# A change to a kernel

A Trainium2 kernel in Tile. Each change is traced through the code before it is run; then its result is given, and at the end why.

## The inputs

From the reference program:

~~~python
D_MODEL = 1024
BATCH = 1
SEQ = 256
DEPTH = 2
EPS = 1e-6
HEAD_DIM = 64
ATTN_PATTERNS = ((128, 1), (512, 4), (2048, 16))
N_ATTN_GROUPS = 3
HEADS_PER_GROUP = 8
N_ATTN_HEADS = N_ATTN_GROUPS * HEADS_PER_GROUP
ATTN_WIDTH = N_ATTN_HEADS * HEAD_DIM
ATTN_OUT_WIDTH = HEADS_PER_GROUP * HEAD_DIM
ROPE_THETA = 10000.0
SSD_WIDTH = 2 * D_MODEL
SSD_HEAD_DIM = 64
SSD_HEADS = SSD_WIDTH // SSD_HEAD_DIM
SSD_GROUPS = 8
SSD_HEADS_PER_GROUP = SSD_HEADS // SSD_GROUPS
SSD_STATE = 128
SSD_CHUNK = 128
SSD_CONV = 4
SSD_XBC_WIDTH = SSD_WIDTH + 2 * SSD_GROUPS * SSD_STATE
LRU_BLOCKS = 16
LRU_BLOCK_WIDTH = 80
LRU_WIDTH = LRU_BLOCKS * LRU_BLOCK_WIDTH
LRU_CONV = 4
LRU_C = 8.0
N_BRANCHES = 3
IN_SPLITS = (ATTN_WIDTH, ATTN_WIDTH, ATTN_WIDTH, SSD_WIDTH, SSD_XBC_WIDTH, SSD_HEADS,
             LRU_WIDTH, LRU_WIDTH, N_BRANCHES * D_MODEL)
IN_COLS = sum(IN_SPLITS)
MOE_GROUPS = 4
EXPERTS_PER_GROUP = 8
N_EXPERTS = MOE_GROUPS * EXPERTS_PER_GROUP
TOP_K = 2
~~~

The reference program's inputs, by name, type and shape:

~~~text
x: float32 [1, 256, 1024]
c: float32 [1, 1024]
positions: int32 [1, 256]
ada_w: float32 [2, 1024, 6144]
ada_b: float32 [2, 6144]
norm1_g: float32 [2, 1024]
norm2_g: float32 [2, 1024]
w_in: float32 [2, 1024, 16416]
ssd_conv_w: float32 [2, 4, 4096]
ssd_conv_b: float32 [2, 4096]
ssd_dt_bias: float32 [2, 32]
ssd_a_log: float32 [2, 32]
ssd_d: float32 [2, 32]
ssd_norm_g: float32 [2, 2048]
lru_conv_w: float32 [2, 4, 1280]
lru_conv_b: float32 [2, 1280]
lru_w_r: float32 [2, 16, 80, 80]
lru_b_r: float32 [2, 1280]
lru_w_i: float32 [2, 16, 80, 80]
lru_b_i: float32 [2, 1280]
lru_lambda: float32 [2, 1280]
w_br_attn: float32 [2, 512, 1024]
w_br_ssd: float32 [2, 2048, 1024]
w_br_lru: float32 [2, 1280, 1024]
w_out: float32 [2, 1024, 1024]
router_wg: float32 [2, 1024, 4]
router_bg: float32 [2, 4]
router_we: float32 [2, 1024, 4, 8]
router_be: float32 [2, 4, 8]
exp_w_gate: float32 [2, 32, 1024, 512]
exp_w_up: float32 [2, 32, 1024, 512]
exp_w_down: float32 [2, 32, 512, 1024]
final_g: float32 [1024]
~~~

## The kernel

This version passes the check below. Parts that the changes do not touch are left out, as marked.

~~~python
import math
from collections import deque
from contextlib import ExitStack, nullcontext
import numpy as np
import concourse.bass as bass
import concourse.tile as tile
from concourse import mybir
F32 = mybir.dt.float32
F32R = mybir.dt.float32r
I32 = mybir.dt.int32
AF = mybir.ActivationFunctionType
OP = mybir.AluOpType
AX = mybir.AxisListType
DEPTH = 2
EPS = 1e-6
NEG = -1e30
CAP = 64
N_PAGES, N_HALF = 42, 11
DENSE, BRANCH, OUT, MOE = (4, 8), (99, 9), (99, 4), (99, 0)
IF_AT, MOE_IF, MOE_CLAIM, MOE_LAST = 8, 6, 7, 3
LEAD, OUT_LEAD = 4, 3
Q0, K0, V0, Z0, X0, DT0, LG0, LX0, MG0 = 0, 1536, 3072, 4608, 6656, 10752, 10784, 12064, 13344
def _chunks():
    ch = []
    def put(kind, i, c0, n=512):
        ch.append((kind, i, [(c0, c0 + n)]))
# ... lines 27 to 51 left out
CHUNKS = _chunks()
CHUNK_W = [sum(hi - lo for lo, hi in pieces) for _, _, pieces in CHUNKS]
CHUNK_AT = [1024 * sum(CHUNK_W[:i]) for i in range(len(CHUNKS) + 1)]
def _straddles(i):
    return 0 < i < 10 and (128 * i) % 80 != 0
LRU_B = [0]
for _i in range(10):
    LRU_B.append(LRU_B[-1] + (4 if _straddles(_i) else 2))
_COLS = {}
# ... lines 61 to 65 left out
NCOL = _nc
MODC = _COLS["cw"][0]
_CONST = {}
# ... lines 69 to 71 left out
    def put(name, a):
        off = sum(p.shape[1] for p in parts)
        _CONST[name] = (off, off + a.shape[1])
        parts.append(np.ascontiguousarray(a, dtype=np.float32))
# ... lines 76 to 93 left out
CONSTS = _consts()
EARLY = _CONST["mask"][0]
def bc(ap, shape):
    return ap.to_broadcast(shape)
class Pages:
    def __init__(self, pool, n):
        self.pool, self.n, self.live, self.on_free = pool, n, 0, None
    def get(self, shape, dtype, name):
        assert self.live < self.n, name
        self.live += 1
        return self.pool.tile(shape, dtype, name=name, tag="page")
    def free(self, n=1):
        self.live -= n
        if self.on_free:
            self.on_free()
class Ring:
    def __init__(self, nc, pages, loads):
        self.nc, self.pages, self.loads = nc, pages, deque(loads)
        self.ready = deque()
        self.reserve = 0
        self.ahead = 8
        pages.on_free = self.pump
        self.on = False
    def start(self):
        self.on = True
        self.pump()
    def pump(self):
        while self.on and self.loads and len(self.ready) < self.ahead and self.pages.live < self.pages.n - self.reserve:
            self.issue()
    def issue(self):
        shape, src = self.loads.popleft()
        t = self.pages.get(shape, F32, "w")
        self.last = self.nc.sync.dma_start(t, src).ins
        self.ready.append(t)
    def take(self):
        if not self.ready:
            self.issue()
        t = self.ready.popleft()
        self.pump()
        return t
class Side:
    def __init__(self):
        self.clock, self.threads = 0, []
    def add(self, gen):
        self.threads.append([self.clock, gen])
    def tick(self, most=3):
        self.clock += 1
        n = 0
        for t in list(self.threads):
            if n >= most:
                break
            if t[0] <= self.clock:
                n += 1
                try:
                    t[0] = self.clock + next(t[1])
                except StopIteration:
                    self.threads.remove(t)
    def drain(self, keep=0):
        while len(self.threads) > keep:
            self.tick(99)
def trunk(tc, a, out):
    nc = tc.nc
    ctx = ExitStack()
    with ctx:
        cpool = ctx.enter_context(tc.tile_pool(name="const", bufs=1))
        small = ctx.enter_context(tc.tile_pool(name="small", bufs=1))
        ppool = ctx.enter_context(tc.tile_pool(name="pages", bufs=N_PAGES))
        psum = ctx.enter_context(tc.tile_pool(name="ps", bufs=1, space=bass.MemoryType.PSUM))
        Trunk(tc, nc, a, out, cpool, small, ppool, psum).run()
class Trunk:
    def __init__(self, tc, nc, a, out, cpool, small, ppool, psum):
        self.tc, self.nc, self.a, self.out = tc, nc, a, out
        self.cpool, self.small, self.psum = cpool, small, psum
        self.pages = Pages(ppool, N_PAGES)
        self.side = Side()
        self.table_op = None
    def const(self, name):
        lo, hi = _CONST[name]
        return self.cn[:, lo:hi]
    def col(self, l, name):
        lo, hi = _COLS[name]
        if lo < MODC:
            return self.modc[:, l, lo:hi]
        assert l == self.cols_of
        return self.cols[:, lo - MODC:hi - MODC]
    def k(self, shape, name, bufs=2, dtype=F32):
        return self.small.tile(shape, dtype, name=name, tag=name, bufs=bufs)
    def half(self, shape, name, dtype=F32):
        return self.small.tile(shape, dtype, name=name, tag="half", bufs=N_HALF)
    def warm(self, f, after):
        t = self.k([128, 1], "warm", 1)
        self.act(t, after, f, scale=0.0)
    def pm(self):
        t = self.psum.tile([128, 512], F32, name="pm", tag="pm", bufs=4)
        return t
    def ps(self):
        t = self.psum.tile([128, 512], F32, name="pside", tag="pside", bufs=4)
        return t
    def after(self, ins):
        return self.tc.issue_after(ins) if ins else nullcontext()
    def mm(self, o, l, r, start=True, stop=True):
        return self.nc.tensor.matmul(o, l, r, start=start, stop=stop, skip_group_check=True)
    def mm3(self, o, lh, ll, rh, rl, start, stop):
        self.mm(o, lh, rh, start, False)
        self.mm(o, lh, rl, False, False)
        self.mm(o, ll, rh, False, stop)
    def tr(self, o, i):
        self.nc.tensor.transpose(o, i, self.ident)
    def act(self, o, i, f, chain=False, **kw):
        if not chain and f in (AF.Copy, AF.Identity, AF.Square):
            self.nc.scalar.activation(out=o, in_=i, func=f, **kw)
            return
        with self.after(self.table_op):
            self.table_op = self.nc.scalar.activation(out=o, in_=i, func=f, **kw).ins
    def copy(self, o, i):
        self.nc.scalar.activation(out=o, in_=i, func=AF.Copy)
    def tt(self, o, x, y, op):
        self.nc.vector.tensor_tensor(out=o, in0=x, in1=y, op=op)
    def ts(self, o, x, s1, op0, s2=None, op1=None):
        if op1 is None:
            self.nc.vector.tensor_scalar(o, x, s1, None, op0=op0)
        else:
            self.nc.vector.tensor_scalar(o, x, s1, s2, op0=op0, op1=op1)
    def stt(self, o, x, s, y, op0, op1):
        self.nc.vector.scalar_tensor_tensor(out=o, in0=x, scalar=s, in1=y, op0=op0, op1=op1)
    def rmax(self, o, x):
        self.nc.vector.tensor_reduce(out=o, in_=x, axis=AX.X, op=OP.max)
    def rsum(self, o, x):
        self.nc.vector.tensor_reduce(out=o, in_=x, axis=AX.X, op=OP.add)
    def split_act(self, hi, lo, src):
        self.copy(hi, src)
        self.tt(lo, src, hi.bitcast(F32), OP.subtract)
    def run(self):
        nc, a = self.nc, self.a
        self.cn = self.cpool.tile([128, CONSTS.shape[1]], F32, name="cn")
        self.modc = self.cpool.tile([128, DEPTH, MODC], F32, name="modc")
        self.x = [self.pages.get([128, 1024], F32, f"x{b}") for b in range(2)]
        cT = self.cpool.tile([128, 8], F32, name="cT")
        pos = self.cpool.tile([128, 2], I32, name="pos")
        nc.scalar.dma_start(cT, a["c"])
        for b in range(2):
            nc.scalar.dma_start(self.x[b], a["x"][b * 128:(b + 1) * 128])
        nc.scalar.dma_start(self.modc, a["modc"])
        nc.scalar.dma_start(self.cn[:, 0:EARLY], a["consts"][:, 0:EARLY])
        nc.gpsimd.dma_start(pos, a["positions"])
        self.load_cols(0)
        self.ident = self.const("ident")
        self.eps = self.cpool.tile([128, 1], F32, name="eps")
        nc.vector.memset(self.eps, EPS)
        self.ler = self.cpool.tile([128, 128], F32R, name="ler")
        self.oner = self.cpool.tile([128, 1], F32R, name="oner")
        self.gtr = self.cpool.tile([128, 128], F32R, name="gtr")
        self.acol = [self.cpool.tile([128, 32], F32, name=f"acol{l}") for l in range(DEPTH)]
        ca = self.k([128, 8], "ca", 1)
        self.act(ca, cT, AF.Silu)
        self.c32 = self.cpool.tile([128, 8, 32], F32, name="c32")
        self.ca = ca
        jobs = self.jobs = [self.layer_jobs(l) for l in range(DEPTH)]
        loads = []
        for l in range(DEPTH):
            for phase in jobs[l]:
                loads += [j.loads[q] for j, q in phase if q is not None]
            loads += self.expert_loads(l)
        self.ring = Ring(nc, self.pages, loads)
        self.dense_claim()
        self.ring.reserve, self.ring.ahead = 6, 99
        self.ring.start()
        with self.after(self.ring.last):
            nc.sync.dma_start(self.cn[:, EARLY:], a["consts"][:, EARLY:])
# ... lines 263 to 266 left out
    def load_cols(self, l):
        self.cols = self.k([128, NCOL - MODC], "cols", 1)
        self.rows = self.k([128, 100], "rows", 1)
        self.nc.gpsimd.dma_start(self.cols, self.a["cols"][l])
        self.nc.gpsimd.dma_start(self.rows, self.a["rows"][l])
        self.cols_of = l
    def rope_tables(self, pos):
        nc = self.nc
        pf = self.k([128, 2], "pf", 1)
        nc.vector.tensor_copy(pf, pos)
        self.cos = self.cpool.tile([128, 2, 32], F32, name="cos")
        self.sin = self.cpool.tile([128, 2, 32], F32, name="sin")
        self.nsin = self.cpool.tile([128, 2, 32], F32, name="nsin")
        t = self.half([128, 2, 2, 32], "ang")
        ang, kk = t[:, 0], t[:, 1]
        for b in range(2):
            self.ts(ang[:, b], self.const("freq"), pf[:, b:b + 1], OP.mult)
        big = 12582912.0
        self.ts(kk, ang, 1.0 / (2 * math.pi), OP.mult, big, OP.add)
        self.ts(kk, kk, big, OP.subtract)
        c1 = 6.28125
        c2 = 0.0019350051879882812
        c3 = 2 * math.pi - c1 - c2
        for c in (c1, c2, c3):
            self.stt(ang, kk, -c, ang, OP.mult, OP.add)
        self.ts(ang, ang, math.pi - 1e-6, OP.min, -(math.pi - 1e-6), OP.max)
        self.act(self.sin, ang, AF.Sin)
        self.stt(kk, ang, -1.0, ang, OP.mult, OP.max)
        self.ts(kk, kk, -1.0, OP.mult, math.pi / 2, OP.add)
        self.act(self.cos, kk, AF.Sin)
        self.ts(self.nsin, self.sin, -1.0, OP.mult)
    def ada_job(self, l, n, kind, i):
        return Job(self, "ada", [([128, 2, 512], self.a["ada_w"][l, n, q]) for q in range(4)], (l, n, kind, i))
    def gate_page(self, l, i):
        g = self.gate[l, i] = self.pages.get([128, 1024], F32, "gate")
        src = self.a["ada_b"][l:l + 1, (2 + 3 * i) * 1024:(3 + 3 * i) * 1024]
        self.nc.gpsimd.dma_start(g, bass.AP(tensor=src.tensor, offset=src.offset, ap=[[0, 128], [1, 1024]]))
    def spread(self, p, row, start=True):
        self.mm(p, self.const("le")[0:1], row, start, True)
    def ada_finish(self, job):
# ... lines 307 to 322 left out
        bias = {0: "bsc1", 8: "bsh1", 16: "bsc2", 24: "bsh2"}[i - i % 8]
        b = self.col(l, bias)[:, i % 8:i % 8 + 4]
        self.tt(o, p[:, 0:4], b, OP.add)
        if i < 8 or 16 <= i < 24:
            g = self.col(l, "n1" if i < 8 else "n2")[:, i % 8:i % 8 + 4]
            self.stt(o, o, 1.0, g, OP.add, OP.mult)
    def rstd(self, o, ss, n):
        self.act(o, ss, AF.Sqrt, scale=1.0 / n, bias=self.eps)
        self.nc.vector.reciprocal(o, o)
    def square(self, b, n, ss, junk):
        self.act(junk, self.x[b][:, 512 * n:512 * n + 512], AF.Square, accum_out=ss[:, n:n + 1])
        if n == 0:
            self.ts(ss[:, 0:1], ss[:, 0:1], 1.0 / 1024, OP.mult, EPS, OP.add)
    def rms(self, ss):
        r = self.k([128, 1], "rs", 4)
        self.act(r, ss[:, 1:2], AF.Sqrt, scale=1.0 / 1024, bias=ss[:, 0:1])
        self.nc.vector.reciprocal(r, r)
        return r
    def norm(self, b, junk):
        ss = self.k([128, 2], "ss", 4)
        for n in range(2):
            self.square(b, n, ss, junk[:, 512 * n:512 * n + 512])
        return self.rms(ss)
    def dense_claim(self):
        self.hT, self.hh, self.hl = [[self.pages.get([128, 4, 256], d, n) for h in range(2)]
                                     for n, d in (("hT", F32), ("hh", F32R), ("hl", F32R))]
    def dense_norm(self, l):
        self.dg = []
        for b in range(2):
            d = self.half([128, 128], "dg")
            self.ts(d, self.ident, self.norm(b, self.hh[b].rearrange("p k t -> p (k t)")), OP.mult)
            self.dg.append(d)
    def dense_x(self, h):
        for kp in (2 * h, 2 * h + 1):
            p = self.ps().rearrange("p (k t) -> p k t", k=2)
            for k in range(2):
                kc = 2 * kp + k
                for b in range(2):
                    self.mm(p[:, k, b * 128:(b + 1) * 128], self.x[b][:, kc * 128:(kc + 1) * 128], self.dg[b])
            self.dense_xT[kp] = p
    def dense_T(self, l, h):
        for i in range(2):
            s = slice(2 * i, 2 * i + 2)
            self.modulate(l, 0, 2 * h + i, self.dense_xT[2 * h + i])
            self.split_act(self.hh[h][:, s], self.hl[h][:, s], self.hT[h][:, s])
            self.prepare_to(2 * h + i + 1 if l else i + 1)
        self.pages.free()
    def modulate(self, l, which, kp, p):
        gs = self.acol[l][:, 16 * which:16 * which + 8]
        sh = self.acol[l][:, 16 * which + 8:16 * which + 16]
        for k in range(2):
            kc = 2 * kp + k
            o = self.hT[kc // 4][:, kc % 4]
            if k:
                self.act(o, p[:, k], AF.Identity, scale=gs[:, kc:kc + 1], bias=sh[:, kc:kc + 1])
            else:
                self.ts(o, p[:, k], gs[:, kc:kc + 1], OP.mult, sh[:, kc:kc + 1], OP.add)
    def x_T(self, kp, xn):
        p = self.ps().rearrange("p (k t) -> p k t", k=2)
        for k in range(2):
            kc = 2 * kp + k
            for b in range(2):
                self.tr(p[:, k, b * 128:(b + 1) * 128], xn[b][:, kc * 128:(kc + 1) * 128])
        return p
    def router_start(self, l):
        gs, sh = self.acol[l][:, 16:24], self.acol[l][:, 24:32]
        wr = self.k([128, 8, 36], "wr", 1)
        self.nc.gpsimd.dma_start(wr, self.a["w_router"][l])
        yield 1
        p = self.ps()
        for kc in range(8):
            self.mm(p[:, 0:36], bc(sh[:, kc:kc + 1], [128, 128]), wr[:, kc], kc == 0, kc == 7)
        self.rbias = self.k([128, 36], "rbias", 1)
        self.tt(self.rbias, p[:, 0:36], self.rows[:, 64:100], OP.add)
        self.tt(wr, wr, bc(gs[:, :, None], [128, 8, 36]), OP.mult)
        self.wr = wr
    def logits(self, n):
        if n == 0:
            self.lbank = self.pm()
        for kp in (2 * n, 2 * n + 1):
            p = self.x_T(kp, self.x)
            o = self.half([128, 2, 256], "xT")
            self.copy(o[:, 0], p[:, 0])
            self.nc.vector.tensor_copy(o[:, 1], p[:, 1])
            for k in range(2):
                kc = 2 * kp + k
                for b in range(2):
                    self.mm(self.lbank[:, b * 36:b * 36 + 36], o[:, k, b * 128:(b + 1) * 128], self.wr[:, kc], kc + b == 0, kc == 7)
    def layer_jobs(self, l):
# ... lines 412 to 418 left out
        for ci, (kind, i, _) in enumerate(CHUNKS):
# ... lines 420 to 424 left out
            if kind == "m":
                n, b = i
                lo, hi = {1: (0, 8), 0: (8, 10), 2: (10, 15)}[b]
                main.append(Job(self, "branch", [([128, 2, 512], a["w_br"][l, n, q]) for q in range(lo, hi)], (l, n, b)))
            if kind == "lg" and i == 1:
                main.append(Job(self, "lru", [([128, LRU_B[2 * q + 2] - LRU_B[2 * q], 128],
                                               a["lru_w"][l][:, LRU_B[2 * q]:LRU_B[2 * q + 2]]) for q in range(5)], (l,)))
            if ci >= (2, 0)[l] and extra:
                main.append(extra.pop(0))
            if kind in ("lx", "lxg", "lg") and gates:
                main.append(gates.pop(0))
        assert not extra and not gates
        loads = []
        for h in range(2):
            for n in range(2):
                loads += [([128, 2, 512], a["w_out"][l, n, 2 * h + q]) for q in range(2)]
        main.append(Job(self, "out", loads, (l,)))
        seq = [(j, q) for j in main for q in range(len(j.loads))]
        if l:
            return [seq]
        c = [[(j, q) for q in range(4)] for j in [self.ada_job(0, n, "c", i) for i, n in ((0, 2), (8, 0), (4, 3), (12, 1))]]
        B, C, X = ([(j, q) for q in range(4)] for j in (main[0], main[1], main[2]))
        return [c[0] + c[1][:3] + [(lambda: self.dense_x(0), None)] + c[1][3:],
                B[:2] + C[:1] + c[2] + c[3][:1] + [(lambda: self.dense_x(1), None)] + c[3][1:] + C[1:2] + X[:2],
                B[2:] + C[2:] + X[2:] + seq[12:]]
    def first_part(self, phases):
        l = 0
        self.dense_norm(l)
        self.nc.vector.tensor_copy(self.c32, bc(self.ca[:, :, None], [128, 8, 32]))
        self.rope_tables(self.pos_in)
        self.nc.vector.tensor_copy(self.ler, self.const("le"))
        self.nc.vector.tensor_copy(self.gtr, self.const("gt"))
        self.nc.vector.tensor_copy(self.oner, self.const("ones"))
        self.begin(phases[0])
        self.go_on()
        self.ring.ahead, self.ring.reserve = DENSE
        self.begin(phases[1], 0)
        self.dense_T(l, 0)
        self.go_on()
    def layer(self, l, phases):
        self.l = l
        self.dense_xT = {}
        self.layer_start(l)
        if l == 0:
            self.gate = {}
            E = mybir.EngineType
            with self.tc.manual_schedule(engines={E.PE, E.Activation, E.DVE, E.Pool}):
                self.first_part(phases)
        else:
            self.dense_norm(l)
            for h in range(2):
                self.dense_x(h)
        if l == 0:
            self.begin(phases[-1], 0)
        self.ring.ahead, self.ring.reserve = DENSE
        for h in range(1 - l, 2):
            self.dense_T(l, h)
        self.go_on()
        self.moe(l)
    def begin(self, jobs, lead=LEAD):
        self.seq, self.split_to = jobs, 0
        self.prepare_to(lead)
    def prepare_to(self, n):
        while self.split_to < min(n, len(self.seq)):
            j, q = self.seq[self.split_to]
            if q is not None:
                j.prepare(q)
            self.split_to += 1
    def go_on(self):
        pend = None
        for i, (j, q) in enumerate(self.seq):
            if q is None:
                j()
                continue
            if q == 0 and j.kind == "tok" and j.arg[1] == "m" and j.arg[2][1] != 1:
                self.ring.ahead, self.ring.reserve = BRANCH
            if j.kind == "out":
                self.ring.ahead, self.ring.reserve = OUT
                if q == 0:
                    self.xnh, self.xnl = [[self.pages.get([128, 1024], F32R, n) for b in range(2)] for n in ("xnh", "xnl")]
            self.prepare_to(i + (OUT_LEAD if j.kind == "out" else LEAD) + 1)
            j.product(q)
            if pend is not None:
                pend.finish()
                pend = None
            if q == len(j.loads) - 1:
                pend = j
            self.side.tick()
        if pend is not None:
            pend.finish()
        self.side.drain()
    def softplus(self, o, x, n):
        t = self.half([128, 4, n], "sp")
        u, s, q, p = (t[:, i] for i in range(4))
        self.stt(u, x, -1.0, x, OP.mult, OP.max)
        self.act(u, u, AF.Exp, scale=-1.0)
        self.ts(s, u, 2.0, OP.add)
        self.nc.vector.reciprocal(s, s)
        self.tt(s, s, u, OP.mult)
# ... lines 524 to 530 left out
    def layer_start(self, l):
        self.xbc, self.yT, self.merged, self.rot = {}, {}, {}, {}
        self.lx, self.lg, self.vt = {}, {}, {}
        self.attn_left = 4
        self.ssd_done, self.rz = 0, None
        self.dt = None
    def dt_start(self, l, bank):
        t = self.half([128, 256], "dtT")
        self.copy(t, bank[:, 0:256])
        self.side.add(self.dt_part(l, t))
# ... lines 541 to 569 left out
    def chunk_done(self, job):
        l, kind, i = job.arg
        B = job.banks
# ... lines 573 to 622 left out
    def conv(self, o, src, w, b):
        self.act(o, src, AF.Identity, scale=w[:, 3:4], bias=b)
        for s in (1, 2, 3):
            self.stt(o[:, s:], src[:, :256 - s], w[:, 3 - s:4 - s], o[:, s:], OP.mult, OP.add)
    def rope(self, src, b):
        o = self.half([128, 6, 2, 32], "rot")
        t = self.half([128, 6, 2, 32], "rott")
        s4 = src[:, 0:384].rearrange("p (e h f) -> p e h f", e=2, h=6)
        self.tt(o.rearrange("p h e f -> p e h f"), s4, bc(self.cos[:, b][:, None, None, :], [128, 2, 6, 32]), OP.mult)
        self.tt(t[:, :, 0], s4[:, 1], bc(self.nsin[:, b][:, None, :], [128, 6, 32]), OP.mult)
        self.tt(t[:, :, 1], s4[:, 0], bc(self.sin[:, b][:, None, :], [128, 6, 32]), OP.mult)
        self.tt(o, o, t, OP.add)
        return o
    def attn_pair(self, l, hp):
        yield 1
        T = {}
# ... lines 639 to 652 left out
        sl = [slice(64 * j, 64 * j + 64) for j in range(2)]
# ... lines 654 to 661 left out
        for gs in ((0, 1), (2,)):
# ... lines 663 to 674 left out
        P = [[Pa[:, j], Pb[j]] for j in range(2)]
# ... lines 676 to 685 left out
        py = self.ps()
# ... lines 687 to 707 left out
    def ssd_groups(self, l, groups):
        yield 1
        while self.dt is None:
            yield 1
        for g in groups:
            yield from self.ssd_group(l, g)
        self.pages.free(2)
    def ssd_group(self, l, g):
        Bt = self.xbc["B", g // 4][:, g % 4]
        Ct = self.xbc["C", g // 4][:, g % 4]
        X = self.xbc["X", g // 2]
# ... lines 719 to 721 left out
        R = []
# ... lines 723 to 726 left out
        L = self.pages.get([128, 2, 4, 128], F32, "L")
        D = self.pages.get([128, 1024], F32, "D")
# ... lines 729 to 749 left out
        E = D[:, 768:1024].rearrange("p (j t) -> p j t", j=2)
# ... lines 751 to 808 left out
    def third(self, u, name, dtype=F32):
        return self.pages.get([128, 4, 256], dtype, name) if u < 2 else self.half([128, 2, 256], name, dtype)
# ... lines 811 to 814 left out
        def x(i):
            return self.lx[i // 4][:, i % 4]
        def done(i):
            p = self.lp.pop(i)
            r, ig = self.lr[i // 4][:, i % 4], self.li[i // 4][:, i % 4]
            self.act(r, p[:, 0], AF.Sigmoid, bias=self.col(l, "lbr")[:, i:i + 1])
            self.act(ig, p[:, 1], AF.Sigmoid, bias=self.col(l, "lbi")[:, i:i + 1])
            self.act(self.lt[i // 4][:, i % 4], r, AF.Tanh, scale=self.k8[:, 0, i:i + 1])
            self.tt(ig, ig, x(i), OP.mult)
# ... lines 824 to 871 left out
    def wait(self, b):
        while b not in self.yT:
            self.side.tick(99)
        return self.yT[b]
    def branch_done(self, job):
        l, n, b = job.arg
        B = job.banks
# ... lines 879 to 908 left out
    def out_half(self, job, n):
        g = self.gate[job.arg[0], 0]
        sl = slice(512 * n, 512 * n + 512)
        for b in range(2):
            t = self.half([128, 512], "ot")
            self.tt(t, job.banks[2 * n + b], g[:, sl], OP.mult)
            self.tt(self.x[b][:, sl], self.x[b][:, sl], t, OP.add)
        if n == 0:
            self.ss = [self.k([128, 2], "ss", 4) for b in range(2)]
        for b in range(2):
            self.square(b, n, self.ss[b], self.half([128, 512], "sq"))
        self.logits(n)
    def out_done(self, job):
        self.out_half(job, 1)
        self.pages.free(5)
    def expert_loads(self, l):
        a, out = self.a, []
        for i in range(16):
            for w, nq in (("exp_g", 4), ("exp_u", 4), ("exp_d", 4)):
                for q in range(nq):
                    for e in (2 * i, 2 * i + 1):
                        out.append(([128, 2, 512], a[w][l, e, q]))
        return out
    def route(self, l, r):
        nc = self.nc
        R = self.half([128, 8, 64], "route")
# ... lines 935 to 949 left out
        def first_max(o, x, mx, wts, r, n):
            t = self.k([128, r, 1], f"rfm{r}", 2)
            self.rmax(mx, x)
            yield
            self.tt(o, x, bc(mx, [128, r, n]), OP.is_equal)
            yield
            self.tt(o, o, bc(wts[:, None, :], [128, r, n]), OP.mult)
            yield
            self.rmax(t, o)
            yield
            self.tt(o, o, bc(t, [128, r, n]), OP.is_equal)
            yield
        def experts():
            yield from first_max(o1, le, m1, self.const("w8"), 8, 8)
            self.stt(lx, o1, -3e38, le, OP.mult, OP.add)
            yield
            yield from first_max(o2, lx, m2, self.const("w8"), 8, 8)
        def groups():
            yield from first_max(oh, gl, m, self.const("w4"), 2, 4)
            self.tt(eg, gl, bc(m, [128, 2, 4]), OP.subtract)
            yield
            self.act(eg, eg, AF.Exp)
            yield
            self.rsum(pg, eg)
            yield
# ... lines 975 to 980 left out
        A = self.k([128, 2, 4, 8], "rA", 1, F32R)
# ... lines 982 to 985 left out
        ones = bc(self.oner, [128, 128])
# ... lines 987 to 1009 left out
        def rest():
            self.stt(self.wo, self.pos, float(CAP) + 0.5, W, OP.is_gt, OP.mult)
            self.rmax(mf, p3[:, 0:32])
            nc.vector.tensor_copy(self.most, mf)
        return rest
    def moe(self, l):
        nc, ring, pages = self.nc, self.ring, self.pages
# ... lines 1017 to 1024 left out
        acol = self.acol[l]
        gs, sh = acol[:, 16:24], acol[:, 24:32]
        g2 = self.gate[l, 1]
        st = {}
        def gather(j):
            S = self.half([128, 2, 4, 64], "S", F32R)
# ... lines 1031 to 1047 left out
        def ways_back(j):
# ... lines 1049 to 1053 left out
            ST = self.half([128, 2, 2, 128], "ST", F32R)
# ... lines 1055 to 1064 left out
        def up_part(i):
# ... lines 1066 to 1068 left out
            for w in range(2):
                p = self.pm()
                for q in range(4):
                    wa, wb = ring.take(), ring.take()
                    for k in range(2):
                        kc = 2 * q + k
                        for e, wt in ((0, wa), (1, wb)):
                            self.mm(p[64 * e:64 * e + 64], xe[kc // 4][:, kc % 4, s0 + 64 * e:s0 + 64 * e + 64], wt[:, k], kc == 0, kc == 7)
                    pages.free(2)
                pb.append(p)
            av = self.half([128, 512], "ea")
            self.act(av, pb[0], AF.Silu)
            self.tt(av, av, pb[1], OP.mult)
            return av
        def turn(av):
            p = self.ps()
            for k in range(4):
                self.tr(p[:, k * 128:(k + 1) * 128], av[:, k * 128:(k + 1) * 128])
            aT = self.half([128, 4, 128], "eaT")
            self.copy(aT.rearrange("p k s -> p (k s)"), p)
            return aT
        def down_part(i, aT, last=False):
            yh, yl = ye
            ws = st[i // 2][2][:, i % 2:i % 2 + 1]
            for n in range(2):
                p = self.pm()
                for q in range(2):
                    wa, wb = ring.take(), ring.take()
                    for k in range(2):
                        kc = 2 * q + k
                        for e, wt in ((0, wa), (1, wb)):
                            self.mm(p[64 * e:64 * e + 64], aT[:, kc, 64 * e:64 * e + 64], wt[:, k], kc == 0, kc == 3)
                    pages.free(2)
                sl = slice(512 * n, 512 * n + 512)
                yt = self.half([128, 512], "yt")
                self.stt(yt, p, ws, g2[:, sl], OP.mult, OP.mult)
                self.split_act(yh[:, sl], yl[:, sl], yt)
                if last:
                    combine(i, n)
        def combine(i, n):
            ST = st[i // 2][1]
            sl = slice(512 * n, 512 * n + 512)
            for b in range(2):
                p = self.ps()
                self.mm(p, ST[:, i % 2, b], ye[0][:, sl], True, False)
                self.mm(p, ST[:, i % 2, b], ye[1][:, sl], False, True)
                self.tt(self.x[b][:, sl], self.x[b][:, sl], p, OP.add)
        xe = [pages.get([128, 4, 256], F32, "xe") for h in range(2)]
        ye = [pages.get([128, 1024], F32R, n) for n in ("yeh", "yel")]
        gather(0)
        ring.ahead, ring.reserve = MOE
        ring.pump()
        rest()
        for i in range(16):
            if i == IF_AT - 1:
                ring.reserve = MOE_IF
            if i == IF_AT:
                self.table_op = None
                self.overflow(l)
                self.table_op = None
                ring.reserve = MOE[1]
            if i == 13:
                ring.reserve = MOE_CLAIM
            av = up_part(i)
            if i == 15:
                self.warm(AF.Sqrt, av[:, 0:1])
            if i:
                for n in range(2):
                    combine(i - 1, n)
            aT = turn(av)
            if i % 2 == 0:
                ways_back(i // 2)
            elif i + 1 < 16:
                gather(i // 2 + 1)
            if i == 14 and l + 1 == DEPTH:
                self.final_gain()
            if i == 14 and l + 1 < DEPTH:
                self.dense_claim()
            if i == 14:
                ring.reserve = MOE_LAST
            if i == 2 and l + 1 < DEPTH:
                self.load_cols(l + 1)
            down_part(i, aT, i == 15)
            if i == 15 and l + 1 < DEPTH:
                self.begin(self.jobs[l + 1][-1], 2)
        pages.free(9)
    def overflow(self, l):
        nc, tc, a = self.nc, self.tc, self.a
        flag = nc.values_load(self.most[0:1, 0:1], min_val=0, max_val=256)
        with tc.If(flag > CAP):
            hT = self.hT = [self.pages.get([128, 4, 256], F32, "hT") for h in range(2)]
            ow = [self.pages.get([128, 2, 512], F32, "ow") for q in range(4)]
            for kp in range(4):
                p = self.ps().rearrange("p (k t) -> p k t", k=2)
                for k in range(2):
                    fs = slice((2 * kp + k) * 128, (2 * kp + k) * 128 + 128)
                    for b in range(2):
                        for i, part in enumerate((self.xnh, self.xnl)):
                            self.mm(p[:, k, b * 128:(b + 1) * 128], part[b][:, fs].bitcast(F32), self.ident, i == 0, i == 1)
                self.modulate(l, 1, kp, p)
            with tc.For_i(0, 32, 1) as e:
                self.table_op = None
                pw = {}
                for w in ("exp_g", "exp_u"):
                    pw[w] = [self.pm(), self.pm()]
                    for q in range(4):
                        t = ow[q]
                        nc.sync.dma_start(t, a[w][l, bass.ds(e, 1), q].rearrange("o p k n -> (o p) k n"))
                        for k in range(2):
                            kc = 2 * q + k
                            for b in range(2):
                                self.mm(pw[w][b], hT[kc // 4][:, kc % 4, b * 128:(b + 1) * 128], t[:, k], kc == 0, kc == 7)
                aT = []
                for b in range(2):
                    av = self.half([128, 512], "oa")
                    self.act(av, pw["exp_g"][b], AF.Silu)
                    self.tt(av, av, pw["exp_u"][b], OP.mult)
                    p = self.ps()
                    for k in range(4):
                        self.tr(p[:, k * 128:(k + 1) * 128], av[:, k * 128:(k + 1) * 128])
                    t = self.half([128, 4, 128], "oaT")
                    self.copy(t.rearrange("p k s -> p (k s)"), p)
                    aT.append(t)
                for n in range(2):
                    pd = [self.pm(), self.pm()]
                    for q in range(2):
                        t = ow[2 * n + q]
                        nc.sync.dma_start(t, a["exp_d"][l, bass.ds(e, 1), 2 * n + q].rearrange("o p k n -> (o p) k n"))
                        for k in range(2):
                            kc = 2 * q + k
                            for b in range(2):
                                self.mm(pd[b], aT[b][:, kc], t[:, k], kc == 0, kc == 3)
                    sl = slice(512 * n, 512 * n + 512)
                    for b in range(2):
                        t = self.half([128, 512], "oy")
                        self.tt(t, pd[b], self.gate[l, 1][:, sl], OP.mult)
                        self.stt(self.x[b][:, sl], t, self.wo[:, b, bass.ds(e, 1)], self.x[b][:, sl], OP.mult, OP.add)
            self.pages.free(6)
    def final_gain(self):
        fg = self.fg = self.pages.get([128, 1024], F32, "fg")
        self.nc.gpsimd.dma_start(fg[0:1], self.a["final_g"])
        for n in range(2):
            p, sl = self.ps(), slice(512 * n, 512 * n + 512)
            self.spread(p, fg[0:1, sl])
            self.copy(fg[:, sl], p)
    def final(self):
        nc, fg = self.nc, self.fg
        for b in range(2):
            o = self.pages.get([128, 1024], F32, "o")
            r = self.norm(b, o)
            for n in range(2):
                sl = slice(512 * n, 512 * n + 512)
                self.stt(o[:, sl], self.x[b][:, sl], r, fg[:, sl], OP.mult, OP.mult)
                nc.sync.dma_start(self.out[b * 128:(b + 1) * 128, sl], o[:, sl])
class Job:
    def __init__(self, T, kind, loads, arg, width=512):
        self.T, self.kind, self.loads, self.arg, self.width = T, kind, loads, arg, width
        self.hl = {}
    def prepare(self, q):
        T = self.T
        w = T.ring.take()
        if self.kind in ("ada", "lru", "dt"):
            self.hl[q] = w
            return
        shape = self.loads[q][0]
        hi = T.pages.get(shape, F32R, "wh")
        lo = T.pages.get(shape, F32R, "wl")
        T.copy(hi, w)
        eng = T.nc.gpsimd if q % 2 and self.kind == "feat" and self.arg[1] in ("B", "C", "X") else T.nc.vector
        eng.tensor_tensor(out=lo, in0=w, in1=hi.bitcast(F32), op=OP.subtract)
        T.pages.free()
        self.hl[q] = (hi, lo)
    def product(self, q):
        T, nq = self.T, len(self.loads)
        if self.kind == "lru":
            T.lru_gates(self.arg[0], q, self.hl.pop(q))
            T.pages.free()
            return
# ... lines 1247 to 1268 left out
                self.banks = [T.ps(), T.ps()] if self.arg == (0, "X", 0) else [T.pm(), T.pm()]
# ... lines 1270 to 1276 left out
        elif self.kind == "out":
# ... lines 1278 to 1281 left out
            h, n, k0 = q // 4, (q // 2) % 2, q % 2
            yh, yl = T.wait(3 + h)
            for b in range(2):
                bs = slice(b * 128, b * 128 + 128)
# ... lines 1286 to 1291 left out
        else:
            if q == 0:
                self.banks = [T.pm(), T.pm()]
            for b in range(2):
                bs = slice(b * 128, b * 128 + 128)
                for k in range(2):
# ... lines 1298 to 1300 left out
                    else:
                        yh, yl = T.wait(self.arg[2])
                    T.mm3(self.banks[b][:, 0:self.width], yh[kc // 4][:, kc % 4, bs], yl[kc // 4][:, kc % 4, bs], hi[:, k], lo[:, k],
                          kc == 0, kc == 2 * nq - 1)
        T.pages.free(2)
    def finish(self):
        T = self.T
        if self.kind in ("lru", "dt"):
            return
        {"ada": T.ada_finish, "tok": T.chunk_done, "feat": T.chunk_done, "branch": T.branch_done,
         "out": T.out_done}[self.kind](self)
def _tiles(w, rows, n):
    lead = w.shape[:-2]
    k = len(lead)
    w = w.reshape(lead + (rows // 256, 2, 128, n, 512))
    return np.ascontiguousarray(w.transpose(tuple(range(k)) + (k + 3, k, k + 2, k + 1, k + 4)))
def lay_out(inp):
    L = DEPTH
    f = {k: np.asarray(v) for k, v in inp.items()}
    def cols(v):
        return v.reshape(L, -1, 128).transpose(0, 2, 1)
# ... lines 1322 to 1341 left out
        at, before = slice(128 * i, 128 * i + 128), slice(128 * i - 128, 128 * i)
# ... lines 1343 to 1370 left out
def kernel(**inputs):
# ... lines 1372 to 1375 left out
    for name, arr in lay_out(inputs).items():
        arrays[f"in_{name}_dram"] = arr
        args[name] = nc.dram_tensor(f"in_{name}_dram", arr.shape, mybir.dt.from_np(arr.dtype), kind="ExternalInput").ap()
    out = nc.dram_tensor("out_0_dram", (256, 1024), F32, kind="ExternalOutput").ap()
# ... lines 1380 to 1384 left out
~~~

## The check

Each version is built for the chip and then run in the instruction-level simulator with its race detector on. The run must end, and the outputs must be finite and agree with the reference within bounds. A version can fail by a data race, a semaphore race, a deadlock, NaN or inf, wrong values, a read of memory that it has not written, or a refusal by the build. The simulator fills memory that was never written with NaN and refuses most reads of bytes that still belong to an earlier tile. Tile gives a tile its slot at its first write; tiles of one tag take their slots in the order in which the code first writes them, while other ready work may be reordered; a deadlock over slots is found when the kernel is built.

## Change 1, to the kernel above

~~~diff
--- before.py
+++ after.py
@@ -231,10 +231,10 @@
         cT = self.cpool.tile([128, 8], F32, name="cT")
         pos = self.cpool.tile([128, 2], I32, name="pos")
         nc.scalar.dma_start(cT, a["c"])
+        nc.scalar.dma_start(self.cn[:, 0:EARLY], a["consts"][:, 0:EARLY])
         for b in range(2):
             nc.scalar.dma_start(self.x[b], a["x"][b * 128:(b + 1) * 128])
         nc.scalar.dma_start(self.modc, a["modc"])
-        nc.scalar.dma_start(self.cn[:, 0:EARLY], a["consts"][:, 0:EARLY])
         nc.gpsimd.dma_start(pos, a["positions"])
         self.load_cols(0)
         self.ident = self.const("ident")
@@ -352,20 +352,48 @@
             d = self.half([128, 128], "dg")
             self.ts(d, self.ident, self.norm(b, self.hh[b].rearrange("p k t -> p (k t)")), OP.mult)
             self.dg.append(d)
-    def dense_x(self, h):
-        for kp in (2 * h, 2 * h + 1):
-            p = self.ps().rearrange("p (k t) -> p k t", k=2)
-            for k in range(2):
-                kc = 2 * kp + k
-                for b in range(2):
-                    self.mm(p[:, k, b * 128:(b + 1) * 128], self.x[b][:, kc * 128:(kc + 1) * 128], self.dg[b])
-            self.dense_xT[kp] = p
+    def dense_x(self, h, i):
+        kp = 2 * h + i
+        p = self.ps().rearrange("p (k t) -> p k t", k=2)
+        for k in range(2):
+            kc = 2 * kp + k
+            for b in range(2):
+                self.mm(p[:, k, b * 128:(b + 1) * 128], self.x[b][:, kc * 128:(kc + 1) * 128], self.dg[b])
+        self.dense_xT[kp] = p
+    def dense_late(self, n):
+        if n == 0:
+            self.ssn = [self.k([128, 2], "ss", 4) for b in range(2)]
+        for b in range(2):
+            self.square(b, n, self.ssn[b], self.hh[b].rearrange("p k t -> p (k t)")[:, 512 * n:512 * n + 512])
+        for kp in (2 * n, 2 * n + 1):
+            self.late_xT[kp] = self.x_T(kp, self.x)
+    def dense_scale(self):
+        p = self.ps()
+        for b in range(2):
+            d = self.half([128, 128], "dg")
+            self.ts(d, self.ident, self.rms(self.ssn[b]), OP.mult)
+            self.mm(p[:, b * 128:(b + 1) * 128], bc(self.const("ones"), [128, 128]), d)
+        self.prepare_to(2)
+        self.rt = self.half([128, 256], "rt")
+        self.nc.vector.tensor_copy(self.rt, p[:, 0:256])
+    def dense_T_late(self, l, h):
+        gs, sh = self.acol[l][:, 0:8], self.acol[l][:, 8:16]
+        for i in range(2):
+            kcs = [4 * h + 2 * i + k for k in range(2)]
+            for kc in kcs:
+                t = self.hT[h][:, kc % 4]
+                self.stt(t, self.late_xT[2 * h + i][:, kc % 2], gs[:, kc:kc + 1], self.rt, OP.mult, OP.mult)
+                self.act(self.hh[h][:, kc % 4], t, AF.Identity, bias=sh[:, kc:kc + 1])
+            for kc in kcs:
+                self.stt(self.hl[h][:, kc % 4], self.hT[h][:, kc % 4], sh[:, kc:kc + 1], self.hh[h][:, kc % 4].bitcast(F32), OP.add, OP.subtract)
+            self.prepare_to(2 * h + i + 1)
+        self.pages.free()
     def dense_T(self, l, h):
         for i in range(2):
             s = slice(2 * i, 2 * i + 2)
             self.modulate(l, 0, 2 * h + i, self.dense_xT[2 * h + i])
             self.split_act(self.hh[h][:, s], self.hl[h][:, s], self.hT[h][:, s])
-            self.prepare_to(2 * h + i + 1 if l else i + 1)
+            self.prepare_to(i + 1)
         self.pages.free()
     def modulate(self, l, which, kp, p):
         gs = self.acol[l][:, 16 * which:16 * which + 8]
@@ -444,22 +472,22 @@
             return [seq]
         c = [[(j, q) for q in range(4)] for j in [self.ada_job(0, n, "c", i) for i, n in ((0, 2), (8, 0), (4, 3), (12, 1))]]
         B, C, X = ([(j, q) for q in range(4)] for j in (main[0], main[1], main[2]))
-        return [c[0] + c[1][:3] + [(lambda: self.dense_x(0), None)] + c[1][3:],
-                B[:2] + C[:1] + c[2] + c[3][:1] + [(lambda: self.dense_x(1), None)] + c[3][1:] + C[1:2] + X[:2],
+        return [c[0] + c[1] + [(lambda: self.dense_x(0, 0), None), (lambda: self.dense_x(0, 1), None)],
+                B[:2] + C[:1] + c[2] + c[3][:1] + [(lambda: self.dense_x(1, 0), None), (lambda: self.dense_x(1, 1), None)] + c[3][1:] + C[1:2] + X[:2],
                 B[2:] + C[2:] + X[2:] + seq[12:]]
     def first_part(self, phases):
         l = 0
+        self.nc.vector.tensor_copy(self.c32, bc(self.ca[:, :, None], [128, 8, 32]))
         self.dense_norm(l)
-        self.nc.vector.tensor_copy(self.c32, bc(self.ca[:, :, None], [128, 8, 32]))
+        self.begin(phases[0])
+        self.go_on()
+        self.ring.ahead, self.ring.reserve = DENSE
+        self.begin(phases[1], 1)
+        self.dense_T(l, 0)
         self.rope_tables(self.pos_in)
         self.nc.vector.tensor_copy(self.ler, self.const("le"))
         self.nc.vector.tensor_copy(self.gtr, self.const("gt"))
         self.nc.vector.tensor_copy(self.oner, self.const("ones"))
-        self.begin(phases[0])
-        self.go_on()
-        self.ring.ahead, self.ring.reserve = DENSE
-        self.begin(phases[1], 0)
-        self.dense_T(l, 0)
         self.go_on()
     def layer(self, l, phases):
         self.l = l
@@ -468,17 +496,19 @@
         if l == 0:
             self.gate = {}
             E = mybir.EngineType
-            with self.tc.manual_schedule(engines={E.PE, E.Activation, E.DVE, E.Pool}):
+            self.computing = {E.PE, E.Activation, E.DVE, E.Pool}
+            with self.tc.manual_schedule(engines=self.computing):
                 self.first_part(phases)
-        else:
-            self.dense_norm(l)
-            for h in range(2):
-                self.dense_x(h)
         if l == 0:
             self.begin(phases[-1], 0)
         self.ring.ahead, self.ring.reserve = DENSE
-        for h in range(1 - l, 2):
-            self.dense_T(l, h)
+        if l == 0:
+            self.dense_T(l, 1)
+        else:
+            with self.tc.manual_schedule(engines=self.computing):
+                self.dense_scale()
+                for h in range(2):
+                    self.dense_T_late(l, h)
         self.go_on()
         self.moe(l)
     def begin(self, jobs, lead=LEAD):
@@ -495,6 +525,9 @@
         for i, (j, q) in enumerate(self.seq):
             if q is None:
                 j()
+                if pend is not None:
+                    pend.finish()
+                    pend = None
                 continue
             if q == 0 and j.kind == "tok" and j.arg[1] == "m" and j.arg[2][1] != 1:
                 self.ring.ahead, self.ring.reserve = BRANCH
@@ -1087,24 +1120,48 @@
             aT = self.half([128, 4, 128], "eaT")
             self.copy(aT.rearrange("p k s -> p (k s)"), p)
             return aT
-        def down_part(i, aT, last=False):
-            yh, yl = ye
-            ws = st[i // 2][2][:, i % 2:i % 2 + 1]
+        def down_mm(aT, p, q):
+            wa, wb = ring.take(), ring.take()
+            for k in range(2):
+                kc = 2 * q + k
+                for e, wt in ((0, wa), (1, wb)):
+                    self.mm(p[64 * e:64 * e + 64], aT[:, kc, 64 * e:64 * e + 64], wt[:, k], kc == 0, kc == 3)
+            pages.free(2)
+        def down_out(i, p, n):
+            sl = slice(512 * n, 512 * n + 512)
+            yt = self.half([128, 512], "yt")
+            self.stt(yt, p, st[i // 2][2][:, i % 2:i % 2 + 1], g2[:, sl], OP.mult, OP.mult)
+            self.split_act(ye[0][:, sl], ye[1][:, sl], yt)
+        def down_part(i, aT):
             for n in range(2):
                 p = self.pm()
                 for q in range(2):
-                    wa, wb = ring.take(), ring.take()
-                    for k in range(2):
-                        kc = 2 * q + k
-                        for e, wt in ((0, wa), (1, wb)):
-                            self.mm(p[64 * e:64 * e + 64], aT[:, kc, 64 * e:64 * e + 64], wt[:, k], kc == 0, kc == 3)
-                    pages.free(2)
-                sl = slice(512 * n, 512 * n + 512)
-                yt = self.half([128, 512], "yt")
-                self.stt(yt, p, ws, g2[:, sl], OP.mult, OP.mult)
-                self.split_act(yh[:, sl], yl[:, sl], yt)
-                if last:
-                    combine(i, n)
+                    down_mm(aT, p, q)
+                down_out(i, p, n)
+        def down_last(i, aT):
+            p = self.pm()
+            down_mm(aT, p, 0)
+            down_mm(aT, p, 1)
+            down_out(i, p, 0)
+            p = self.pm()
+            down_mm(aT, p, 0)
+            combine(i, 0)
+            if l + 1 < DEPTH:
+                self.late_xT = {}
+                self.dense_late(0)
+            else:
+                self.final_square(0)
+            down_mm(aT, p, 1)
+            down_out(i, p, 1)
+            if l + 1 == DEPTH:
+                self.final_gained(0)
+            combine(i, 1)
+            if l + 1 < DEPTH:
+                self.begin(self.jobs[l + 1][-1], 1)
+                self.dense_late(1)
+            else:
+                self.final_square(1)
+                self.final_gained(1)
         def combine(i, n):
             ST = st[i // 2][1]
             sl = slice(512 * n, 512 * n + 512)
@@ -1148,9 +1205,11 @@
                 ring.reserve = MOE_LAST
             if i == 2 and l + 1 < DEPTH:
                 self.load_cols(l + 1)
-            down_part(i, aT, i == 15)
-            if i == 15 and l + 1 < DEPTH:
-                self.begin(self.jobs[l + 1][-1], 2)
+            if i < 15:
+                down_part(i, aT)
+            else:
+                with self.tc.manual_schedule(engines=self.computing):
+                    down_last(i, aT)
         pages.free(9)
     def overflow(self, l):
         nc, tc, a = self.nc, self.tc, self.a
@@ -1211,15 +1270,27 @@
             p, sl = self.ps(), slice(512 * n, 512 * n + 512)
             self.spread(p, fg[0:1, sl])
             self.copy(fg[:, sl], p)
+    def final_square(self, n):
+        if n == 0:
+            self.o = [self.pages.get([128, 1024], F32, "o") for b in range(2)]
+            self.ssn = [self.k([128, 2], "ss", 4) for b in range(2)]
+        for b in range(2):
+            self.square(b, n, self.ssn[b], self.half([128, 512], "sq"))
+    def final_gained(self, n):
+        sl = slice(512 * n, 512 * n + 512)
+        for b in range(2):
+            self.tt(self.o[b][:, sl], self.x[b][:, sl], self.fg[:, sl], OP.mult)
     def final(self):
-        nc, fg = self.nc, self.fg
-        for b in range(2):
-            o = self.pages.get([128, 1024], F32, "o")
-            r = self.norm(b, o)
-            for n in range(2):
-                sl = slice(512 * n, 512 * n + 512)
-                self.stt(o[:, sl], self.x[b][:, sl], r, fg[:, sl], OP.mult, OP.mult)
-                nc.sync.dma_start(self.out[b * 128:(b + 1) * 128, sl], o[:, sl])
+        with self.tc.manual_schedule(engines=self.computing):
+            for b in range(2):
+                r = self.rms(self.ssn[b])
+                for n in range(2):
+                    o = self.o[b][:, 512 * n:512 * n + 512]
+                    if b:
+                        self.ts(o, o, r, OP.mult)
+                    else:
+                        self.act(o, o, AF.Copy, scale=r)
+                    (self.nc.scalar if n else self.nc.sync).dma_start(self.out[b * 128:(b + 1) * 128, 512 * n:512 * n + 512], o)
 class Job:
     def __init__(self, T, kind, loads, arg, width=512):
         self.T, self.kind, self.loads, self.arg, self.width = T, kind, loads, arg, width
~~~

### Trace

1. The diff, hunk by hunk.
- `run`: the load of `cn[:, 0:EARLY]` moves ahead of the loads of `x` and `modc` on the scalar DMA queue.
- `dense_x(h, i)`: handles one pair of columns per call, so one `pside` tile per call.
- `dense_late`, `dense_scale`, `dense_T_late`: new layer-1 norm path. Touches `ss`, the pages `hh`/`hl`/`hT`, `half` tiles `dg` and `rt`, and `pside` banks through `x_T` and `ps()`.
- `dense_T`: `prepare_to(i + 1)` always.
- `layer_jobs`, `first_part`: the lambdas are split and moved; `rope_tables` and the constant copies come later; `begin(phases[1], 1)`.
- `layer`: layer 1 now runs `dense_scale`, then `dense_T_late` twice, under `manual_schedule`.
- `go_on`: a pending job is finished after a lambda.
- `moe`: `down_part` is split into `down_mm`, `down_out`, `down_last`; the `down_last` of expert pair 15 runs under `manual_schedule`.
- `final_square`, `final_gained`, `final`: two `o` pages, `ss`, `sq`, and output DMAs on two queues.

2. The `cn` move. Does any reader lose its producer? The destination bytes and source are the same and only the queue position differs. Tile tracks the write to `cn` and its readers, so `ident` still waits for it. Closed by `nc.scalar.dma_start(self.cn[:, 0:EARLY], ...)`, still before `self.const("ident")`.

3. `dense_x(h, i)` in layer 0. `kp = 2 * h + i` gives 0, 1 in phase 0 and 2, 3 in phase 1. `dense_T(l, 0)` reads `dense_xT[0]` and `[1]` after phase 0, and `dense_T(l, 1)` reads 2 and 3 after phase 1. At most two of the four `pside` tiles are held between phases, since 0 and 1 are read before phase 1's `go_on`. `ada_finish` is partly left out, so its own banks cannot be counted there.

4. `go_on`. Does `c[1]` finish twice? After its q = 3, `pend = j`; the first lambda runs, then `pend.finish()` and `pend = None`. The second lambda finds `None`. At the end `pend` is `None` again. One finish, closed by `pend = None`.

5. `rope_tables` moved after `dense_T(l, 0)`. Its `cos`, `sin` and `nsin` are written before the second `self.go_on()`, where feature jobs begin, and so before any token job. `ler`, `gtr` and `oner` are likewise written there. Could phase 0 need them? Its jobs are the two `ada` jobs `c[0]` and `c[1]`; `ada_finish` is left out in part, and the printed `spread` uses `const("le")`, not `ler`. Nothing printed is broken.

6. Ring order in `down_last`. `expert_loads` gives `exp_d` as q = 0..3, each for both experts. The calls `down_mm(aT, p, 0)`, `(…,1)`, then again 0, 1 take 8 pages in that order. kc runs 0,1 then 2,3 for each half, and `start` is at kc 0. This matches the old loop n = 0,1 by q = 0,1.

7. Operands of the new instructions. `bc(self.const("ones"), [128, 128])` as stationary, `d` as moving, both F32: each output row is the sum over partitions of a diagonal, so `rt[:, t]` holds the rstd of token t on every partition. The `stt` in `dense_T_late` has `in0` in PSUM and `in1` (`rt`) in SBUF, one PSUM tensor input, which the Trainium skill's PSUM page allows for VectorE. `hl = (hT + sh) - hh` is a legal two-step form. Values look right.

8. Pages in layer 0's tail. Reserve is `MOE_LAST` = 3, so the ring stops at `live` 39. `begin(..., 1)` takes one ready tile, gets two (41 at most) and frees one: 40, under 42. After `pages.free(9)` the pump refills to 39; `prepare_to(2)` reaches 41, then 40. `dense_T_late(l, 0)` frees one: 39. Then `prepare_to(3)` and `(4)` reach at most 41 and 42, the second get being asserted at live 41. No assertion fails.

9. PSUM banks of the new layer-1 path. `ps()` has `tag="pside", bufs=4`; each tile is `[128, 512]` F32, 2 KiB, one bank. The pool also holds four `pm`, so all 8 banks are used. `pside` uses in `down_last` for l = 0, in order:
- `combine(15, 0)`: two tiles, read by the `tt` into `x[b]`, then released.
- `dense_late(0)`: `x_T(0)` and `x_T(1)`, kept as `late_xT[0]`, `late_xT[1]`.
- `combine(15, 1)`: two tiles in the other two slots, released after their adds.
- `dense_late(1)`: `x_T(2)` and `x_T(3)`, kept as `late_xT[2]`, `late_xT[3]`.

Four slots are now held by four kept tiles.

10. Who reads the kept tiles? Only `self.stt(t, self.late_xT[2 * h + i][:, kc % 2], gs[...], self.rt, ...)` in `dense_T_late`. `dense_late` itself reads nothing from them, and `begin` does not either. So none is released before those `stt` instructions.

11. Next in layer 1 comes `dense_scale`, whose first line is `p = self.ps()`: a fifth `pside` tile. Its first write is `self.mm(p[:, b * 128:(b + 1) * 128], bc(...), d)`, and a slot is needed there. Could a slot be free? Slots: `late_xT[0..3]`, count 4 of 4. Release of any of them needs its `stt`. That `stt` reads `self.rt`, written by `tensor_copy(self.rt, p[:, 0:256])`, which reads `p`, which needs the slot.

12. Could reordering break the cycle? It is a data dependence: matmul into `p` → copy to `rt` → `stt` on `late_xT` → release of a slot → matmul into `p`. No order of ready work avoids it, and `manual_schedule` fixes the order of `dense_scale` before `dense_T_late` in any case. The old path used four tiles from `dense_x` and no fifth: its scale was in `dg`, folded into the matmul.

13. Remaining places. Layer 0 runs the old `dense_T`, so it does not meet this. `final_square` and `final_gained`: the `o` pages are first written by `final_gained(0)` before `final` scales them in place, and `ssn` is completed by `final_square(1)` before `rms`. `final_square` frees nothing early; the `o` DMAs wait on the in-place scaling through Tile. No fault there.

14. Weighing. The slot cycle over `pside` holds on every schedule and is found when the kernel is built, before any simulated value. The partly hidden lines cannot release the tiles earlier, because a reader that depends on `rt` is printed. The forecast is a deadlock over the four `pside` slots at `dense_scale` of layer 1.

Verdict before the run: it deadlocks (chance of passing: 4 in 100).

### Result

The version deadlocked.

~~~text
DeadlockException: Deadlock detected!
Tile pside_9293 (needed by I-9299, InstMatmult from kernel.py::195) is waiting for a slot of tag 'pside' (without tag= or offset=, a tile's tag is its name) of pool 'ps' (bufs=4); all of that tag's slots are held by pside_9228, pside_9233, pside_9264, pside_9269.
If the tiles on a line above must be live at the same time, raise bufs= for their tag or give some of them another tag.
  line 1451, in kernel: with tile.TileContext(nc) as tc:
~~~

## Trying a fix

Steps 9 to 12 found it: `pside_9228`, `pside_9233`, `pside_9264` and `pside_9269` are the four `late_xT` tiles; `pside_9293`, needed by I-9299, is `dense_scale`'s `p`. It must come from outside that tag; the four `pm` slots have no pending reader there.

~~~diff
--- before.py
+++ after.py
@@ -369,5 +369,5 @@
             self.late_xT[kp] = self.x_T(kp, self.x)
     def dense_scale(self):
-        p = self.ps()
+        p = self.pm()
         for b in range(2):
             d = self.half([128, 128], "dg")
~~~

The matmul into `p` no longer waits for a `late_xT` tile, so `rt` can be written and the four `stt` readers follow. The last `pm` tile of `down_last` is released by `down_out(i, p, 1)`, which does not need `rt`; layer 1's jobs take `pm` pairs only later, and PSUM stays at eight banks. Remaining risks are in code the build had not passed: pages peaking at 42, and `AF.Copy` with a tensor scale in `final`. Chance of passing: 84 in 100.

The patched version passed the check.

The run confirms that the slot cycle is gone and that the pages and `final` pass the check; the patched version was not run on a chip. The patch cures the fault, adds no other ordering edge by hand and keeps the whole change. Corrections: "the four `stt` readers" are eight, two per `late_xT` tile. "It must come from outside that tag" is too strong: by the printed code, making `rt` after the squares of `dense_late(1)` and before its `x_T` calls would also break the cycle, though that was not run. "No pending reader" holds for readers that need `rt`.

## Why change 1 failed

A slot comes back only after its tile's last reader, so when such tiles hold every slot of a tag, what the readers of at least one of them need must not itself need another slot of that tag. By the check's rule the new tile needs its slot at its first write, here the first matmul into `p`. Before the change, layer 1's `dense_T` read its four tiles with no such need: the scale sat in `dg`, made without PSUM before the first `dense_x` matmul.

On a chip. The build stops while the instructions are being ordered, so no program exists and nothing reaches a chip.

The trace in hindsight. The forecast was right by the true cause, and steps 9 to 12 decided it.

Step 3's "at most two of the four `pside` tiles" counts only the tiles of `dense_x`. `product` takes two more through `T.ps()` for the job with `self.arg == (0, "X", 0)`, and `X[:2]` stands in phase 1. If `main[2]` is that job, as its name suggests (the lines that settle it are left out), four are held before `dense_T(l, 1)`, with the change and without it. The page counts of step 8 (39, 41, 40, then at most 42) fit `N_PAGES` of 42.

Steps 3 and 5 leaned on the left-out `ada_finish`. The first result bears out the slot count of steps 9 to 11; that the patched version passed supports the closings of steps 2 to 8 and 13 in the simulator only.

To carry over. When a change keeps tiles of one tag live across a later step, count the kept tiles against the tag's `bufs`; if they fill it, ask whether the data that their readers need is itself produced through one more tile of that tag.
